# A change to a kernel

A Trainium2 kernel in raw Bass for eight cores. Each change is traced through the code before it is run; then its result is given, and at the end why.

## The inputs

From the reference program:

~~~python
D_MODEL = 1024
BATCH = 2
SEQ = 8192
DEPTH = 1
POOL_WIDTH = D_MODEL // 2
POOL_WINDOWS = (2, 4, 8, 16)
N_POOL_GROUPS = len(POOL_WINDOWS)
POOL_GROUP = POOL_WIDTH // N_POOL_GROUPS
ATTN_WIDTH = D_MODEL // 2
N_HEADS = 4
HEAD_DIM = ATTN_WIDTH // (2 * N_HEADS)
V_DIM = 2 * HEAD_DIM
Q_BLOCK = 128
N_BRANCHES = 2
D_FF = 4 * D_MODEL
IN_WIDTH = POOL_WIDTH + 2 * ATTN_WIDTH + N_HEADS * V_DIM + N_BRANCHES * D_MODEL
EPS = 1e-6
def setup_inputs(seed: int = 0) -> dict:
    key = jax.random.key(seed)
    ks = jax.random.split(key, 20)
    f32 = jnp.float32
    nrm = lambda k, shape, s: (jax.random.normal(k, shape, f32) * s).astype(f32)
    return {
        "x": nrm(ks[0], (BATCH, SEQ, D_MODEL), 1.0),
        "norm1_g": 1.0 + nrm(ks[1], (DEPTH, D_MODEL), 0.05),
        "w_in": nrm(ks[2], (DEPTH, D_MODEL, IN_WIDTH), D_MODEL ** -0.5),
        "gate_b": nrm(ks[3], (DEPTH, N_BRANCHES * D_MODEL), 0.02),
        "pool_w": nrm(ks[4], (DEPTH, N_POOL_GROUPS, POOL_GROUP, POOL_GROUP), POOL_GROUP ** -0.5),
        "pool_scale": 1.0 + nrm(ks[5], (DEPTH, POOL_WIDTH), 0.05),
        "q_norm_g": 1.0 + nrm(ks[6], (DEPTH, HEAD_DIM), 0.05),
        "k_norm_g": 1.0 + nrm(ks[7], (DEPTH, HEAD_DIM), 0.05),
        "lambda_q1": nrm(ks[8], (DEPTH, HEAD_DIM), 0.1),
        "lambda_k1": nrm(ks[9], (DEPTH, HEAD_DIM), 0.1),
        "lambda_q2": nrm(ks[10], (DEPTH, HEAD_DIM), 0.1),
        "lambda_k2": nrm(ks[11], (DEPTH, HEAD_DIM), 0.1),
        "subln_g": 1.0 + nrm(ks[12], (DEPTH, V_DIM), 0.05),
        "w_branch_a": nrm(ks[13], (DEPTH, POOL_WIDTH, D_MODEL), POOL_WIDTH ** -0.5),
        "w_branch_b": nrm(ks[14], (DEPTH, N_HEADS * V_DIM, D_MODEL), (N_HEADS * V_DIM) ** -0.5),
        "w_out": nrm(ks[15], (DEPTH, D_MODEL, D_MODEL), D_MODEL ** -0.5),
        "norm2_g": 1.0 + nrm(ks[16], (DEPTH, D_MODEL), 0.05),
        "w_ff1": nrm(ks[17], (DEPTH, D_MODEL, D_FF), D_MODEL ** -0.5),
        "w_ff2": nrm(ks[18], (DEPTH, D_FF, D_MODEL), D_FF ** -0.5),
    }
~~~

## The kernel

This version passes the check below. Parts that the changes do not touch are left out, as marked.

~~~python
import math
from contextlib import ExitStack
import numpy as np
import concourse.bass as bass
import concourse.mybir as mybir
from concourse.bass_utils import run_bass_kernel_spmd
from concourse.alu_op_type import AluOpType as ALU
F32 = mybir.dt.float32
BF16 = mybir.dt.bfloat16
U8 = mybir.dt.uint8
AF = mybir.ActivationFunctionType
D = 1024
SEQ = 8192
NCORES = 8
SCALE = 0.125
EPS = 1e-6
SLOPES = [2.0 ** (-8.0 * (h + 1) / 4) for h in range(4)]
LAMBDA_INIT = 0.8 - 0.6 * math.exp(-0.3 * 0)
POOL_W = (2, 4, 8, 16)
NEG = -30000.0
NG = 16
NDIST = 16
def bcol(d, r, h):
    return (d * 4 + r) * 4 + h
ENGS = ("sync", "act", "pool", "dve", "pe")
class Tok:
    __slots__ = ("name", "w", "r", "dead")
    def __init__(self, name=""):
        self.name = name
        self.w = None
        self.r = {}
        self.dead = False
class Mem:
    def __init__(self):
        self.regs = []
    def tok(self, off, n, name=""):
        new = Tok(name)
        keep = []
        for lo, hi, o in self.regs:
            if lo < off + n and off < hi:
                o.dead = True
                for ins in ([o.w] if o.w is not None else []) + list(o.r.values()):
                    cur = new.r.get(ins.stream)
                    if cur is None or cur.idx < ins.idx:
                        new.r[ins.stream] = ins
                if not (off <= lo and hi <= off + n):
                    keep.append((lo, hi, o))
            else:
                keep.append((lo, hi, o))
        keep.append((off, off + n, new))
        self.regs = keep
        return new
class Ins:
    __slots__ = ("eng", "fn", "waits", "stream", "idx", "signal")
    def __init__(self, eng, fn, stream):
        self.eng = eng
        self.fn = fn
        self.waits = []
        self.stream = stream
        self.idx = None
        self.signal = False
class Prog:
    def __init__(self):
        self.q = {e: [] for e in ENGS}
        self.streams = {}
        self.waited = {e: {} for e in ENGS}
        self.pending = {e: [] for e in ENGS}
    def barrier(self):
        lasts = [st[-1] for st in self.streams.values() if st]
        for e in ENGS:
            self.pending[e] = list(lasts)
    def emit(self, eng, fn, reads=(), writes=(), stream=None):
        is_dma = stream is not None
        sname = stream if is_dma else eng
        ins = Ins(eng, fn, sname)
        st = self.streams.setdefault(sname, [])
        ins.idx = len(st)
        deps = []
        for t in list(reads) + list(writes):
            assert not t.dead, t.name
        for t in reads:
            if t.w is not None:
                deps.append(t.w)
        for t in writes:
            if t.w is not None:
                deps.append(t.w)
            deps.extend(t.r.values())
        if self.pending[eng]:
            deps.extend(self.pending[eng])
            self.pending[eng] = []
        wd = self.waited[eng]
        need = {}
        for d in deps:
            if (not is_dma) and eng == "pe" and d.stream == "pe":
                continue
            if d.stream not in ENGS:
                d = self.streams[d.stream][-1]
            if wd.get(d.stream, -1) >= d.idx:
                continue
            if need.get(d.stream) is None or need[d.stream].idx < d.idx:
                need[d.stream] = d
        for sn, d in need.items():
            d.signal = True
            wd[sn] = d.idx
            ins.waits.append(d)
        st.append(ins)
        for t in reads:
            t.r[sname] = ins
        for t in writes:
            t.w = ins
            t.r = {}
        self.q[eng].append(ins)
        return ins
    def finalize(self, nc, sems, final_waits):
        val = {}
        for sname, st in self.streams.items():
# ... lines 117 to 126 left out
        def run(eng):
            e = engobj[eng]
            for ins in self.q[eng]:
                for d in ins.waits:
                    e.wait_ge(sems[d.stream], val[id(d)])
                r = ins.fn(e)
                if ins.signal:
                    r.then_inc(sems[ins.stream], 16 if ins.stream not in ENGS else 1)
            for d in final_waits.get(eng, ()):
                e.wait_ge(sems[d.stream], val[id(d)])
        return run
def I(name, *a, **k):
    return lambda e: getattr(e, name)(*a, **k)
class Alloc:
    def __init__(self, ranges):
        self.ranges = [[lo, hi] for lo, hi in ranges]
    def get(self, n):
        n = (n + 63) // 64 * 64
        for r in self.ranges:
            if r[1] - r[0] >= n:
                o = r[0]
                r[0] += n
                return o
        raise RuntimeError(f"arena OOM for {n}: {self.ranges}")
SCRATCH = 8192
ARENA_BYTES = 212736 + 16384 - SCRATCH
GB = 8256
VS = 130
def build_nc():
    nc = bass.Bass("TRN2", target_bir_lowering=False, dynamic_dma_scratch_size=SCRATCH)
    def din(name, shape):
        return nc.dram_tensor(name, shape, F32, kind="ExternalInput").ap()
    xkv = din("xkv", [SEQ, D])
    xhalo = din("xhalo", [256, D])
    biastab = din("biastab", [128, NDIST * 16])
    corr = din("corr", [128, 64])
    w_in = din("w_in", [D, 4096])
    gate_b = din("gate_b", [128, 16])
    pool_w = din("pool_w", [512, 128])
    pool_scale = din("pool_scale", [128, 4])
    g1c = din("g1c", [128, 8])
    g1b = din("g1b", [128, D])
    g2b = din("g2b", [128, D])
    gq = din("gq", [128, 1])
    gk = din("gk", [128, 1])
    lam = din("lam", [128, 256])
    subg = din("subg", [128, 1])
    w_a = din("w_a", [512, D])
    w_b = din("w_b", [512, D])
    w_o = din("w_o", [D, D])
    w_1 = din("w_1", [D, 4096])
    w_2 = din("w_2", [4096, D])
    cst = din("cst", [128, 3 * 128])
    out = nc.dram_tensor("out", [2048, D], F32, kind="ExternalOutput").ap()
    x1s = nc.dram_tensor("x1s", [2048, D], F32, kind="Internal").ap()
    def dbf(name, shape):
        return nc.dram_tensor(name, shape, BF16, kind="Internal").ap()
# ... lines 184 to 186 left out
    P = Prog()
    M = Mem()
    es = ExitStack()
    with es:
        arena = es.enter_context(nc.sbuf_tensor("arena", [128, ARENA_BYTES], U8))
        psum = es.enter_context(nc.psum_tensor("psum", [128, 4096], F32))
        stream_names = list(ENGS) + ["ld_c0", "ld_c1", "ld_cp", "ldx0", "ldx1", "ldx2", "lws0", "lws1", "lws2",
                                     "pc0", "pc1", "pc2", "pc3", "lw0", "lw1", "lw2", "ldn0", "ldn1", "ldr0", "ldr1",
                                     "sx0", "sx1", "sx2", "sx3", "ldo0", "ldo1", "so0", "so1", "ld_g2"] + [f"lf{i}" for i in range(8)]
        sems = {n: es.enter_context(nc.semaphore(n)) for n in stream_names}
        block = es.enter_context(nc.Block())
        def view(off, shape, dt):
            esz = 4 if dt == F32 else 2
            n = 1
            for d_ in shape:
                n *= d_
            v = arena[:, off:off + n * esz].bitcast(dt)
            if len(shape) == 2:
                return v.rearrange("p (a b) -> p a b", b=shape[1])
            if len(shape) == 1:
                return v
            return v.rearrange("p (a b c) -> p a b c", b=shape[1], c=shape[2])
        def bank(i):
            return psum[:, 512 * i:512 * (i + 1)]
        tb = [Tok(f"bank{i}") for i in range(8)]
        rr = [0]
        def nb():
            i = rr[0]
            rr[0] = (i + 1) % 8
            return i
# ... lines 217 to 219 left out
        o_bias = A0.get(NDIST * 16 * 4)
        KV0 = A0.get(NG * GB)
        Q0 = A0.get(16384)
        T0 = A0.get(0)
        ident = view(o_ident, [128], BF16)
        blk64 = view(o_blk, [128], BF16)
        tri = view(o_tri, [128], BF16)
        small = view(o_small, [128], F32)
        biasv = view(o_bias, [NDIST * 16], F32)
        R = [KV0 + 4 * GB * i for i in range(4)]
        t_const = Tok("const"); t_small = Tok("small"); t_bias = Tok("bias"); t_tri = Tok("tri")
        t_g1c = Tok("g1c"); t_lamc = Tok("lamc"); t_subg = Tok("subg")
        for i, o_, t_ in ((0, o_ident, t_const), (2, o_blk, t_const), (1, o_tri, t_tri)):
            P.emit("pool", I("dma_start", out=view(o_, [128], BF16), in_=cst[:, 128 * i:128 * (i + 1)]),
                   writes=[t_], stream="ld_cp")
        P.emit("sync", I("dma_start", out=small[:, 28:36], in_=g1c), writes=[t_g1c], stream="ld_c0")
        KTg = [view(KV0 + g * GB, [4, 512], BF16) for g in range(NG)]
        Vg = [view(KV0 + g * GB + 4096, [4, 4 * VS], BF16) for g in range(NG)]
        QT = [view(Q0 + 4096 * s, [4, 512], BF16) for s in range(4)]
        t_KT = [None] * NG
        t_V = [None] * NG
        t_Q = [M.tok(Q0 + 4096 * s, 4096, f"Q{s}") for s in range(4)]
        o_wm = [T0, T0 + 8192, T0 + 16384]
        o_hT = [T0 + 24576, T0 + 32768]
        o_xs = [T0 + 40960 + 4096 * i for i in range(3)]
        o_hb = [T0 + 53248, T0 + 55296]
        o_sq = [T0 + 57344, T0 + 58368]
        o_lnr = [T0 + 59392, T0 + 61440]
        o_hTh = T0 + 63488
        wv, wk, wq = [view(o, [8, 512], BF16) for o in o_wm]
        t_wm = [M.tok(o, 8192, "wm") for o in o_wm]
        xs = [view(o, [1024], F32) for o in o_xs]; t_xs = [M.tok(o, 4096, "xs") for o in o_xs]
        hbs = [view(o, [1024], BF16) for o in o_hb]; t_hb = [M.tok(o, 2048, "hb") for o in o_hb]
        hTs = [view(o, [8, 512], BF16) for o in o_hT]
        t_hTa = [M.tok(o, 8192, "hTa") for o in o_hT]
        t_hT = [[Tok("hT") for _ in range(4)] for _ in range(2)]
        sqs = [view(o, [512], BF16) for o in o_sq]; t_sq = [M.tok(o, 1024, "sq") for o in o_sq]
        lnr = [view(o, [512], F32) for o in o_lnr]; t_lnr = [M.tok(o, 2048, "lnr") for o in o_lnr]
        hTh = view(o_hTh, [8, 256], BF16); t_hTh = M.tok(o_hTh, 4096, "hTh")
        t_sc = [Tok(f"sc{i}") for i in range(8)]
        t_ro = [Tok(f"ro{i}") for i in range(16)]
        ssi = [0]
        blkctr = [0]
        def norm_stats(src, t_src, junk, t_junk, dstcol, t_dst):
            c = ssi[0] % 8
            ssi[0] += 1
            ss = small[:, 8 + c:9 + c]
            P.emit("act", I("activation", out=junk, in_=src, func=AF.Square, accum_out=ss),
                   reads=[t_src], writes=[t_junk, t_sc[c]])
            lnv = small[:, dstcol:dstcol + 1] if dstcol is not None else small[:, 16 + c:17 + c]
            t_l = t_dst if dstcol is not None else t_sc[c]
            wl = [t_l] if t_l is t_sc[c] else [t_l]
            P.emit("act", I("activation", out=lnv, in_=ss, func=AF.Ln, scale=1.0 / D, bias=EPS),
                   reads=[t_sc[c]], writes=wl)
            P.emit("act", I("activation", out=lnv, in_=lnv, func=AF.Exp, scale=-0.5),
                   reads=[t_l], writes=wl)
            return lnv, t_l
        def norm_B(hb, t_hb_, dst, t_dst, bi):
            bkb = bank(bi).bitcast(BF16)
            for kc in range(8):
                P.emit("pe", I("transpose", out=bkb[:, kc * 128:(kc + 1) * 128],
                               in_=hb[:, kc * 128:(kc + 1) * 128], identity=ident),
                       reads=[t_hb_, t_const], writes=[tb[bi]])
            src = bkb.rearrange("p (k t) -> p k t", t=128)
            P.emit("dve", I("tensor_copy", out=dst, in_=src), reads=[tb[bi]], writes=t_dst)
        def sched_AB(Apieces, NA, NB_, a_at, b_at):
            for i, a in enumerate(Apieces):
                a()
                for k in range(len(NB_)):
                    if b_at[k] == i:
                        NB_[k]()
                for k in range(len(NA)):
                    if a_at[k] == i:
                        NA[k]()
        def norm_pieces(srcs):
            NA, NB_ = [], []
            for (src, dst, t_dst, own) in srcs:
                st = {}
                def pa(src=src, own=own, st=st):
                    x_ = blkctr[0] % 3
                    k = blkctr[0] % 2
                    blkctr[0] += 1
                    st["k"] = k
                    P.emit("sync", I("dma_start", out=xs[x_], in_=src), writes=[t_xs[x_]], stream=f"ldx{x_}")
                    lnv, t_l = norm_stats(xs[x_], t_xs[x_], hbs[k], t_hb[k],
                                          36 + own if own is not None else None, t_ro[own] if own is not None else None)
                    P.emit("dve", I("tensor_scalar", out=hbs[k], in0=xs[x_], scalar1=lnv, scalar2=None, op0=ALU.mult),
                           reads=[t_xs[x_], t_l], writes=[t_hb[k]])
                def pb(dst=dst, t_dst=t_dst, st=st):
                    norm_B(hbs[st["k"]], t_hb[st["k"]], dst, t_dst, nb())
                NA.append(pa)
                NB_.append(pb)
            return NA, NB_
        def group_srcs(g):
            hs = g % 2
            return [(xkv[(g * 4 + r) * 128:(g * 4 + r + 1) * 128, :], hTs[hs][:, :, r * 128:(r + 1) * 128],
                     [t_hT[hs][r]], g if r == 0 else None) for r in range(4)]
        qk_ctr = [0]
        pend = []
        def flush_pend(keep):
            while len(pend) > keep:
                pend.pop(0)()
        def proj_pieces(g):
            hs = g % 2
            hT = hTs[hs]
            th = t_hT[hs]
            t_KT[g] = M.tok(KV0 + g * GB, 4096, f"KT{g}")
            if t_V[g] is None:
                t_V[g] = M.tok(KV0 + g * GB + 4096, 4 * 4 * VS * 2, f"V{g}")
            def norm_tail(bi, gcol, dst, t_dst, srcv):
                sl = qk_ctr[0] % 2
                qk_ctr[0] += 1
                P.emit("act", I("activation", out=sqs[sl], in_=bank(bi), func=AF.Square),
                       reads=[tb[bi]], writes=[t_sq[sl]])
                def fin():
                    bj = nb()
                    P.emit("pe", I("matmul", bank(bj), lhsT=blk64, rhs=sqs[sl], start=True, stop=True),
                           reads=[t_const, t_sq[sl]], writes=[tb[bj]])
                    P.emit("act", I("activation", out=lnr[sl], in_=bank(bj), func=AF.Ln, scale=1.0 / 64, bias=EPS),
                           reads=[tb[bj]], writes=[t_lnr[sl]])
                    P.emit("act", I("activation", out=lnr[sl], in_=lnr[sl], func=AF.Exp, scale=-0.5),
                           reads=[t_lnr[sl]], writes=[t_lnr[sl]])
                    lv = lnr[sl] if srcv is bank else lnr[sl].rearrange("p (h t) -> p h t", t=128)
                    bv = bank(bi) if srcv is bank else bank(bi).rearrange("p (h t) -> p h t", t=128)
                    P.emit("dve", I("scalar_tensor_tensor", out=dst, in0=bv, scalar=small[:, gcol:gcol + 1], in1=lv,
                                    op0=ALU.mult, op1=ALU.mult),
                           reads=[tb[bi], t_lnr[sl], t_small], writes=[t_dst])
                pend.append(fin)
            def v_piece(r):
                def piece():
                    flush_pend(0)
                    bi = nb()
                    for kc in range(8):
                        P.emit("pe", I("matmul", bank(bi), lhsT=hT[:, kc, r * 128:(r + 1) * 128], rhs=wv[:, kc, :],
                                       start=(kc == 0), stop=(kc == 7)),
                               reads=[t_wm[0], th[r]], writes=[tb[bi]])
                    P.emit("dve", I("tensor_copy", out=Vg[g][:, r, :].rearrange("p (h e) -> p h e", e=VS)[:, :, 0:128],
                                    in_=bank(bi).rearrange("p (h e) -> p h e", e=128)),
                           reads=[tb[bi]], writes=[t_V[g]])
                return piece
            def k_piece(h):
                def piece():
                    bi = nb()
                    for kc in range(8):
                        P.emit("pe", I("matmul", bank(bi), lhsT=wk[:, kc, h * 128:(h + 1) * 128], rhs=hT[:, kc, :],
                                       start=(kc == 0), stop=(kc == 7)),
                               reads=[t_wm[1]] + th, writes=[tb[bi]])
                    flush_pend(0)
                    norm_tail(bi, 1, KTg[g][:, h, :], t_KT[g], bank)
                return piece
            def q_piece():
                bi = nb()
                for h in range(4):
                    for kc in range(8):
                        P.emit("pe", I("matmul", bank(bi)[:, h * 128:(h + 1) * 128], lhsT=wq[:, kc, h * 128:(h + 1) * 128],
                                       rhs=hT[:, kc, 0:128], start=(kc == 0), stop=(kc == 7)),
                               reads=[t_wm[2], th[0]], writes=[tb[bi]])
                flush_pend(0)
                norm_tail(bi, 0, QT[g // 4][:, :, (g % 4) * 128:(g % 4 + 1) * 128], t_Q[g // 4], None)
            return [v_piece(r) for r in range(4)] + [k_piece(h) for h in range(4)] + [q_piece]
        def ones_cols(g):
            if t_V[g] is None:
                t_V[g] = M.tok(KV0 + g * GB + 4096, 4 * 4 * VS * 2, f"V{g}")
            vv = view(KV0 + g * GB + 4096, [16, VS], BF16)
            P.emit("pool", I("memset", vv[:, :, 128:129], 1.0), writes=[t_V[g]])
        stg_off = [KV0 + 10 * GB, KV0 + 12 * GB, KV0 + 14 * GB]
        t_stg = [M.tok(o, 16384, "stg") for o in stg_off]
        stgv = [view(o, [8, 512], F32) for o in stg_off]
        def load_wm(i, c0):
            for hk in range(2):
                P.emit("sync", I("dma_start", out=stgv[i][:, hk * 4:hk * 4 + 4, :],
                                 in_=w_in[hk * 512:(hk + 1) * 512, c0:c0 + 512].rearrange("(k p) c -> p k c", p=128)),
                       writes=[t_stg[i]], stream=f"lws{i}")
        def conv_wm(i, w_, eng):
            for kc in range(8):
                sc = small[:, 28 + kc:29 + kc]
                if eng == "act":
                    P.emit("act", I("activation", out=w_[:, kc, :], in_=stgv[i][:, kc, :], func=AF.Copy, scale=sc),
                           reads=[t_stg[i], t_g1c], writes=[t_wm[i]])
                else:
                    P.emit(eng, I("tensor_scalar", out=w_[:, kc, :], in0=stgv[i][:, kc, :], scalar1=sc, scalar2=None, op0=ALU.mult),
                           reads=[t_stg[i], t_g1c], writes=[t_wm[i]])
        NA, NB_ = norm_pieces(group_srcs(0))
        NA[0](); NA[1]()
        load_wm(0, 1536)
        NB_[0]()
        NA[2](); NB_[1]()
        load_wm(1, 1024)
        conv_wm(0, wv, "dve")
        NA[3](); NB_[2]()
        load_wm(2, 512)
        NB_[3]()
        P.emit("sync", I("dma_start", out=small[:, 0:1], in_=gq), writes=[t_small], stream="ld_c1")
        P.emit("sync", I("dma_start", out=small[:, 1:2], in_=gk), writes=[t_small], stream="ld_c1")
        P.emit("sync", I("dma_start", out=small[:, 2:3], in_=subg), writes=[t_subg], stream="ld_c1")
        P.emit("sync", I("dma_start", out=small[:, 24:28], in_=pool_scale), writes=[t_small], stream="ld_c1")
        o_lam = T0 + 67584
        lamv = view(o_lam, [256], F32)
        t_lam = M.tok(o_lam, 1024, "lam")
        P.emit("sync", I("dma_start", out=lamv, in_=lam), writes=[t_lam], stream="ld_c1")
        P.emit("sync", I("dma_start", out=biasv, in_=biastab), writes=[t_bias], stream="ld_c1")
        conv_wm(1, wk, "act")
        conv_wm(2, wq, "pool")
        for g in range(NG):
            ones_cols(g)
        NH, NHB = norm_pieces([(xhalo[i * 128:(i + 1) * 128, :], hTh[:, :, i * 128:(i + 1) * 128], [t_hTh], None)
                               for i in range(2)])
        for g in range(NG):
            A = proj_pieces(g)
            if g + 1 < NG:
                NA, NB_ = norm_pieces(group_srcs(g + 1))
                sched_AB(A, NA, NB_, [0, 2, 4, 6], [2, 4, 6, 8])
            else:
                sched_AB(A, NH, NHB, [0, 2], [3, 5])
        flush_pend(0)
        P.emit("dve", I("scalar_tensor_tensor", out=lamv[:, 0:64], in0=lamv[:, 0:64], scalar=1.0, in1=lamv[:, 64:128],
                        op0=ALU.mult, op1=ALU.mult, accum_out=small[:, 4:5]),
               reads=[t_lam], writes=[t_lam, t_lamc])
        P.emit("dve", I("scalar_tensor_tensor", out=lamv[:, 128:192], in0=lamv[:, 128:192], scalar=1.0, in1=lamv[:, 192:256],
                        op0=ALU.mult, op1=ALU.mult, accum_out=small[:, 5:6]),
               reads=[t_lam, t_lamc], writes=[t_lam, t_lamc])
        P.emit("act", I("activation", out=small[:, 4:6], in_=small[:, 4:6], func=AF.Exp), reads=[t_lamc], writes=[t_lamc])
        P.emit("dve", I("tensor_tensor", out=small[:, 3:4], in0=small[:, 5:6], in1=small[:, 4:5], op=ALU.subtract),
               reads=[t_lamc], writes=[t_lamc])
        P.emit("dve", I("tensor_scalar", out=small[:, 3:4], in0=small[:, 3:4], scalar1=-LAMBDA_INIT, scalar2=None, op0=ALU.add),
               reads=[t_lamc], writes=[t_lamc])
        P.emit("dve", I("tensor_scalar", out=small[:, 2:3], in0=small[:, 2:3], scalar1=1.0 - LAMBDA_INIT, scalar2=None, op0=ALU.mult),
               reads=[t_subg], writes=[t_subg])
        t_pc = [Tok(f"pc{i}") for i in range(4)]
        def precast(dst, src, r0, r1, c0, c1, sc0, grp):
            P.emit("pool", I("dma_start", out=dst[r0:r1, c0:c1], in_=src[r0:r1, sc0:sc0 + (c1 - c0)]),
                   reads=[t_V[NG - 1]], writes=[t_pc[grp]], stream=f"pc{grp}")
        for r in range(0, 1024, 256):
            precast(wo_b, w_o, r, r + 256, 0, 1024, 0, 0)
# ... lines 454 to 465 left out
        for r in range(0, 4096, 256):
            precast(w2_b, w_2, r, r + 256, 0, 1024, 0, 3)
        o_onT = T0
        o_t = T0 + 16384; o_o = [T0 + 18432, T0 + 20480]; o_on = [T0 + 22528, T0 + 23552]
        o_Oev = [T0 + 24576, T0 + 28736]
        o_junk = T0 + 32896
        o_Qz = [T0 + 40960, T0 + 43008]
        NPT = 4
        o_PT = [T0 + 45056 + 2048 * i for i in range(NPT)]
        onT = view(o_onT, [4, 2048], BF16)
        t_onT = None
        tmp = view(o_t, [4, 128], F32)
        oo = [view(o, [4, 128], F32) for o in o_o]
        on = [view(o, [4, 128], BF16) for o in o_on]
        Oev = [view(o, [4, 2, 129], F32) for o in o_Oev]
        Oflat = [view(o, [1032], F32) for o in o_Oev]
        junk = view(o_junk, [128], F32)
        Qz = [view(o, [4, 256], BF16) for o in o_Qz]
        PT = [view(o, [1024], BF16) for o in o_PT]
        t_Qz = [M.tok(o, 2048, "Qz") for o in o_Qz]
        t_PT = [M.tok(o, 2048, "PT") for o in o_PT]
        t_onT = [M.tok(o_onT, 16384, "onTall")]
        t_onS = [Tok(f"onT{s}") for s in range(4)]
        t_t = M.tok(o_t, 2048, "t"); t_o = [M.tok(o, 2048, "o") for o in o_o]; t_on = [M.tok(o, 1024, "on") for o in o_on]
        t_Oev = [M.tok(o, 4128, "Oev") for o in o_Oev]
        t_junk = M.tok(o_junk, 512, "junk")
        t_rz = [Tok("rz") for _ in range(2)]; t_ssq = [Tok("ssq") for _ in range(2)]; t_rs = [Tok("rs") for _ in range(2)]
        for k in range(2):
            P.emit("dve", I("memset", Qz[k], 0.0), writes=[t_Qz[k]])
        def make_qz(idx, s, h):
            k = idx % 2
            for c in range(2):
                pr = slice(64 * c, 64 * c + 64)
                P.emit("dve", I("tensor_copy", out=Qz[k][pr, :, 128 * c:128 * c + 128],
                                in_=QT[s][pr, h, :].rearrange("p (i t) -> p i t", t=128)),
                       reads=[t_Q[s]], writes=[t_Qz[k]])
# ... lines 502 to 521 left out
        NT = len(tiles)
# ... lines 523 to 548 left out
        def emit_pv(tl):
            s, h, d, r, i0 = tl["s"], tl["h"], tl["d"], tl["r"], tl["i0"]
            pt = tl["pt"]
            last = tl.get("last", False)
            for i in range(i0, 4):
                g = 4 * s + i - d
                for c in range(2):
                    a = i * 2 + c
                    ob = bank(4 + a // 3)[:, 129 * (a % 3):129 * (a % 3) + 129]
                    P.emit("pe", I("matmul", ob, lhsT=PT[pt][:, a * 128:(a + 1) * 128], rhs=Vg[g][:, r, h * VS:h * VS + 129],
                                   start=(a in tl["st"]), stop=last, skip_group_check=True),
                           reads=[t_V[g], t_PT[pt]], writes=[tb[4 + a // 3]])
        def fin1(idx):
# ... lines 562 to 566 left out
            P.emit("dve", I("reciprocal", out=rz, in_=Oev[k][:, :, :, 128]), reads=[t_Oev[k]], writes=[t_rz[k]])
            P.emit("dve", I("tensor_scalar", out=rz[:, :, 1], in0=rz[:, :, 1], scalar1=small[:, 3:4], scalar2=None, op0=ALU.mult),
                   reads=[t_rz[k], t_lamc], writes=[t_rz[k]])
            for i in range(4):
                P.emit("dve", I("tensor_scalar", out=tmp[:, i, :], in0=Oev[k][:, i, 0, 0:128], scalar1=rz[:, i, 0:1],
                                scalar2=None, op0=ALU.mult), reads=[t_Oev[k], t_rz[k]], writes=[t_t])
            for i in range(4):
                P.emit("dve", I("scalar_tensor_tensor", out=oo[k][:, i, :], in0=Oev[k][:, i, 1, 0:128], scalar=rz[:, i, 1:2],
                                in1=tmp[:, i, :], op0=ALU.mult, op1=ALU.add), reads=[t_Oev[k], t_rz[k], t_t], writes=[t_o[k]])
            for i in range(4):
                P.emit("dve", I("scalar_tensor_tensor", out=junk, in0=oo[k][:, i, :], scalar=1.0, in1=oo[k][:, i, :],
                                op0=ALU.mult, op1=ALU.mult, accum_out=small[:, 72 + 4 * k + i:73 + 4 * k + i]),
                       reads=[t_o[k]], writes=[t_junk, t_ssq[k]])
        def fin2(idx):
            k = idx % 2
            rs = small[:, 80 + 4 * k:84 + 4 * k]
            P.emit("act", I("activation", out=rs, in_=small[:, 72 + 4 * k:76 + 4 * k], func=AF.Ln, scale=1.0 / 128, bias=EPS),
                   reads=[t_ssq[k]], writes=[t_rs[k]])
            P.emit("act", I("activation", out=rs, in_=rs, func=AF.Exp, scale=-0.5), reads=[t_rs[k]], writes=[t_rs[k]])
            for i in range(4):
                P.emit("dve", I("tensor_scalar", out=on[k][:, i, :], in0=oo[k][:, i, :], scalar1=rs[:, i:i + 1], scalar2=None,
                                op0=ALU.mult), reads=[t_o[k], t_rs[k]], writes=[t_on[k]])
        def fin3(idx, s, h):
            k = idx % 2
            b7 = bank(7).bitcast(BF16)
            for i in range(4):
                P.emit("pe", I("transpose", out=b7[:, i * 128:(i + 1) * 128], in_=on[k][:, i, :], identity=ident),
                       reads=[t_on[k], t_const], writes=[tb[7]])
            P.emit("dve", I("tensor_scalar", out=onT[:, h, s * 512:(s + 1) * 512], in0=b7[:, 0:512], scalar1=small[:, 2:3],
                            scalar2=None, op0=ALU.mult), reads=[tb[7], t_subg] + t_onT, writes=[t_onS[s]])
        o_wo = R[3]; o_wa = R[3] + 16384; o_wb = R[3] + 24576
        o_wg = R[2]
        o_wu = R[1]; o_wp = R[1] + 8192; o_g1b3 = R[1] + 9216; o_gb = o_g1b3 + 4096; o_corr = o_gb + 64
        wo = view(o_wo, [8, 1024], BF16); wa = view(o_wa, [4, 1024], BF16); wb = view(o_wb, [4, 1024], BF16)
        wg = view(o_wg, [8, 2048], BF16)
        wu = view(o_wu, [8, 512], BF16); wp = view(o_wp, [4, 128], BF16)
        g1b3 = view(o_g1b3, [1024], F32); gbv = view(o_gb, [16], F32); corrv = view(o_corr, [4, 16], F32)
        T = {}
        def load_p3a_group(grp):
            def go(name, off, n, dstv, srcap, nk):
                T[name] = M.tok(off, n, name)
                for k2 in range(0, nk, 4):
                    P.emit("sync", I("dma_start", out=dstv[:, k2:k2 + 4, :],
                                     in_=srcap[k2 * 128:(k2 + 4) * 128, :].rearrange("(k p) c -> p k c", p=128)),
                           reads=[t_pc[grp]], writes=[T[name]], stream=f"lw{grp}")
            if grp == 0:
                go("wo", o_wo, 16384, wo, wo_b, 8)
                go("wa", o_wa, 8192, wa, wa_b, 4)
                go("wb", o_wb, 8192, wb, wb_b, 4)
            elif grp == 1:
                go("wg", o_wg, 32768, wg, wg_b, 8)
# ... lines 618 to 642 left out
        hbc = [0]
        def lazy(name, off, n):
            if name not in T:
                T[name] = M.tok(off, n, name)
            return T[name]
        def p3a_norm(s, bankf):
            d = s % 2
            NA, NB_ = [], []
            for blk in range(4):
                st = {}
                def pa(blk=blk, st=st):
                    k = hbc[0] % 2
                    hbc[0] += 1
                    st["k"] = k
                    g = 4 * s + blk
                    tx = lazy(f"xn{k}", o_xn[k], 4096)
                    th_ = lazy(f"hb3{k}", o_hb3[k], 2048)
                    P.emit("sync", I("dma_start", out=xn[k], in_=xkv[g * 512:g * 512 + 128, :]), writes=[tx], stream=f"ldn{k}")
                    P.emit("dve", I("scalar_tensor_tensor", out=hb3[k], in0=xn[k], scalar=small[:, 36 + g:37 + g], in1=g1b3,
                                    op0=ALU.mult, op1=ALU.mult), reads=[tx, T["g1b"], t_ro[g]], writes=[th_])
                def pb(blk=blk, st=st):
                    k = st["k"]
                    t_h = lazy(f"hT3{d}", o_hT3[d], 8192)
                    norm_B(hb3[k], T[f"hb3{k}"], hT3s[d][:, :, blk * 128:(blk + 1) * 128], [t_h], bankf())
# ... lines 667 to 669 left out
        LAG = 2
        sched = []
        hooks = {}
        def at(i, fn):
            hooks.setdefault(i, []).append(fn)
        starts = [i for i, t_ in enumerate(tiles) if t_.get("first")]
# ... lines 676 to 691 left out
        for _ in range(LAG):
# ... lines 693 to 699 left out
        LASTIDX = len(order) - 1
# ... lines 701 to 706 left out
        def load_w1(q):
            t_w1[q] = M.tok(o_w1[q], 16384, f"w1{q}")
            for hk in range(2):
                P.emit("sync", I("dma_start", out=w1[q][:, hk * 4:hk * 4 + 4, :],
                                 in_=w1_b[hk * 512:(hk + 1) * 512, q * 1024:(q + 1) * 1024].rearrange("(k p) c -> p k c", p=128)),
                       reads=[t_pc[3]], writes=[t_w1[q]], stream=f"lf{q}")
        def load_w2(q):
            t_w2[q] = M.tok(o_w2[q], 16384, f"w2{q}")
            for hk in range(2):
                P.emit("sync", I("dma_start", out=w2[q][:, hk * 4:hk * 4 + 4, :],
                                 in_=w2_b[q * 1024 + hk * 512:q * 1024 + (hk + 1) * 512, :].rearrange("(k p) c -> p k c", p=128)),
                       reads=[t_pc[3]], writes=[t_w2[q]], stream=f"lf{4 + q}")
        def halo_u():
            T["uh"] = M.tok(o_uh, 4096, "uh")
            for g in range(4):
                bi = nb()
                for kc in range(8):
                    P.emit("pe", I("matmul", bank(bi)[:, 0:256], lhsT=wu[:, kc, g * 128:(g + 1) * 128], rhs=hTh[:, kc, :],
                                   start=(kc == 0), stop=(kc == 7)),
                           reads=[T["wu"], t_hTh], writes=[tb[bi]])
                P.emit("act", I("activation", out=uh[:, g, :], in_=bank(bi)[:, 0:256], func=AF.Copy),
                       reads=[tb[bi]], writes=[T["uh"]])
        def p3a_comp(s):
# ... lines 730 to 768 left out
            def pool2():
                for g in range(4):
                    bi = nb()
                    P.emit("pe", I("matmul", bank(bi), lhsT=wp[:, g, :], rhs=pooled[:, g, :], start=True, stop=True),
                           reads=[T["wp"], t_pooled], writes=[tb[bi]])
                    P.emit("act", I("activation", out=mixed[:, g, :], in_=bank(bi), func=AF.Copy, scale=small[:, 24 + g:25 + g]),
                           reads=[tb[bi], t_small], writes=[t_mixed])
# ... lines 776 to 789 left out
            def br_piece(fo_):
                def piece():
                    b_ya, b_yb = nb(), nb()
                    for g in range(4):
                        P.emit("pe", I("matmul", bank(b_ya), lhsT=wa[:, g, fo_ * 128:(fo_ + 1) * 128],
                                       rhs=mixed[:, g, :], start=(g == 0), stop=(g == 3)),
                               reads=[T["wa"], t_mixed], writes=[tb[b_ya]])
                    for h in range(4):
                        P.emit("pe", I("matmul", bank(b_yb), lhsT=wb[:, h, fo_ * 128:(fo_ + 1) * 128],
                                       rhs=onT[:, h, s * 512:(s + 1) * 512], start=(h == 0), stop=(h == 3)),
                               reads=[T["wb"], t_onS[s]] + t_onT, writes=[tb[b_yb]])
                    tm = fo_ % 2
                    g0i = (fo_ % 2) * 2
                    P.emit("dve", I("tensor_tensor", out=tmpm[tm], in0=bank(b_ya), in1=gts[g0i], op=ALU.mult),
                           reads=[tb[b_ya], t_gt[g0i]], writes=[t_tm[tm]])
                    P.emit("dve", I("tensor_tensor", out=gts[g0i + 1], in0=bank(b_yb), in1=gts[g0i + 1], op=ALU.mult),
                           reads=[tb[b_yb], t_gt[g0i + 1]], writes=[t_gt[g0i + 1]])
                    P.emit("pool", I("tensor_tensor", out=merged[:, fo_, :], in0=tmpm[tm], in1=gts[g0i + 1], op=ALU.add),
                           reads=[t_tm[tm], t_gt[g0i + 1]], writes=[t_merged])
                return piece
            def out_piece(blk):
                def piece():
                    k = blk % 2
                    txr = lazy(f"xr{k}", o_xr[k], 4096)
                    g = 4 * s + blk
                    P.emit("sync", I("dma_start", out=xr[k], in_=xkv[g * 512:g * 512 + 128, :]), writes=[txr], stream=f"ldr{k}")
                    for half in range(2):
                        bi = nb()
# ... lines 818 to 844 left out
        def p3b_norm(n, s):
            d = n % 2
            NA, NB_ = [], []
            for blk in range(4):
                st = {}
                def pa(blk=blk, st=st):
                    k = hbc[0] % 2
                    hbc[0] += 1
                    st["k"] = k
                    r0 = s * 512 + blk * 128
                    P.emit("sync", I("dma_start", out=xn[k], in_=x1s[r0:r0 + 128, :]),
                           reads=[t_x1d[s][blk]], writes=[T[f"xn{k}"]], stream=f"ldn{k}")
                    lnv, t_l = norm_stats(xn[k], T[f"xn{k}"], hb3[k], T[f"hb3{k}"], None, None)
                    P.emit("dve", I("scalar_tensor_tensor", out=hb3[k], in0=xn[k], scalar=lnv, in1=g2bv, op0=ALU.mult, op1=ALU.mult),
                           reads=[T[f"xn{k}"], t_l, T["g2"]], writes=[T[f"hb3{k}"]])
                def pb(blk=blk, st=st):
                    k = st["k"]
                    t_h = lazy(f"h2T{d}", o_h2T[d], 8192)
                    norm_B(hb3[k], T[f"hb3{k}"], h2Ts[d][:, :, blk * 128:(blk + 1) * 128], [t_h], nb())
# ... lines 864 to 868 left out
        for s in (3, 2, 1, 0):
            p1, main, outs = p3a_comp(s)
            A = [p1]
            if s == 3:
                A = [p1, lambda: fin3(LASTIDX, 0, 3)]
# ... lines 874 to 877 left out
            if s > 0:
                NA, NB_ = p3a_norm(s - 1, nb)
# ... lines 880 to 884 left out
            else:
                NA, NB_ = p3b_norm(0, 3)
# ... lines 887 to 940 left out
        for n, s in enumerate((3, 2, 1, 0)):
            A = p3b_comp(n, s)
            if n + 1 < 4:
                NA, NB_ = p3b_norm(n + 1, 3 - n - 1)
# ... lines 945 to 950 left out
        def _(e):
            run("sync")
        @block.scalar
        def _(e):
            run("act")
        @block.gpsimd
        def _(e):
            run("pool")
        @block.vector
        def _(e):
            run("dve")
        @block.tensor
        def _(e):
            run("pe")
    return nc
def group_order(j):
    return [j] + [r for r in range(4) if r != j]
def core_rows(c):
    b, j = c // 4, c % 4
    return b, np.concatenate([np.arange(128) + 128 * (4 * m + j) for m in range(16)])
def make_bias(j):
    tab = np.zeros((128, NDIST * 16), np.float32)
    p = np.arange(128, dtype=np.float64)
    ordr = group_order(j)
    for d in range(NDIST):
        for r in range(4):
            for h in range(4):
                rel = 128 * (-4 * d + ordr[r] - j) + p - 64
                masked = d == 0 and ordr[r] > j
                tab[:, bcol(d, r, h)] = NEG if masked else SLOPES[h] * rel
    return tab
_NC_CACHE = {}
def kernel(x, norm1_g, w_in, gate_b, pool_w, pool_scale, q_norm_g, k_norm_g,
# ... lines 984 to 990 left out
    def cols(v, n):
        return np.ascontiguousarray(f(v).reshape(n, 128).T)
    ident = np.eye(128, dtype=np.float32)
    tri = (np.arange(128)[None, :] >= np.arange(128)[:, None]).astype(np.float32)
    blk = np.kron(np.eye(2, dtype=np.float32), np.ones((64, 64), np.float32))
    cst = np.ascontiguousarray(np.concatenate([ident, tri, blk], axis=1))
    lamrow = np.concatenate([f(lambda_q1)[0], f(lambda_k1)[0], f(lambda_q2)[0], f(lambda_k2)[0]])
    shared = {
        "w_in": f(w_in)[0], "gate_b": cols(f(gate_b)[0], 16), "pool_w": np.ascontiguousarray(f(pool_w)[0].reshape(512, 128)),
        "pool_scale": cols(f(pool_scale)[0], 4), "g1b": np.ascontiguousarray(np.tile(f(norm1_g)[0][None, :], (128, 1))),
        "g1c": cols(f(norm1_g)[0], 8),
        "g2b": np.ascontiguousarray(np.tile(f(norm2_g)[0][None, :], (128, 1))),
        "gq": np.ascontiguousarray(np.tile(f(q_norm_g)[0], 2)[:, None]),
        "gk": np.ascontiguousarray(np.tile(f(k_norm_g)[0], 2)[:, None]),
        "lam": np.ascontiguousarray(np.tile(lamrow[None, :], (128, 1))),
        "subg": np.ascontiguousarray(f(subln_g)[0][:, None]),
        "w_a": f(w_branch_a)[0], "w_b": f(w_branch_b)[0], "w_o": f(w_out)[0],
        "w_1": f(w_ff1)[0], "w_2": f(w_ff2)[0], "cst": cst,
    }
    in_maps = []
    for c in range(NCORES):
        b, j = c // 4, c % 4
        xb = x[b].reshape(NG, 4, 128, D)
        xkv = np.ascontiguousarray(xb[:, group_order(j)].reshape(SEQ, D))
        xhalo = np.zeros((16, 16, D), np.float32)
        for m in range(16):
            q0 = 128 * (4 * m + j)
            if q0 > 0:
                xhalo[m] = x[b, q0 - 16:q0]
        corr = np.ones((4, 16), np.float32)
        if j == 0:
            for g, w in enumerate(POOL_W):
# ... lines 1023 to 1028 left out
        m["corr"] = np.ascontiguousarray(np.tile(corr.reshape(1, 64), (128, 1)))
# ... lines 1030 to 1037 left out
~~~

## The check

Each version is built for the chip and then run in the instruction-level simulator with its race detector on. The run must end, and the outputs must be finite and agree with the reference within bounds. A version can fail by a data race, a semaphore race, a deadlock, NaN or inf, wrong values, a read of memory that it has not written, or a refusal by the build. The simulator fills memory that was never written with NaN and refuses most reads of bytes that still belong to an earlier tile.

## Change 1, to the kernel above

~~~diff
--- before.py
+++ after.py
@@ -33,6 +33,13 @@
 class Mem:
     def __init__(self):
         self.regs = []
+    def toks(self, off, n, count, name=""):
+        first = self.tok(off, n, name)
+        more = [Tok(name) for _ in range(count - 1)]
+        for t in more:
+            t.r = dict(first.r)
+            self.regs.append((off, off + n, t))
+        return [first] + more
     def tok(self, off, n, name=""):
         new = Tok(name)
         keep = []
@@ -170,7 +177,7 @@
     gq = din("gq", [128, 1])
     gk = din("gk", [128, 1])
     lam = din("lam", [128, 256])
-    subg = din("subg", [128, 1])
+    subg = din("subg", [128, 128])
     w_a = din("w_a", [512, D])
     w_b = din("w_b", [512, D])
     w_o = din("w_o", [D, D])
@@ -192,7 +199,7 @@
         psum = es.enter_context(nc.psum_tensor("psum", [128, 4096], F32))
         stream_names = list(ENGS) + ["ld_c0", "ld_c1", "ld_cp", "ldx0", "ldx1", "ldx2", "lws0", "lws1", "lws2",
                                      "pc0", "pc1", "pc2", "pc3", "lw0", "lw1", "lw2", "ldn0", "ldn1", "ldr0", "ldr1",
-                                     "sx0", "sx1", "sx2", "sx3", "ldo0", "ldo1", "so0", "so1", "ld_g2"] + [f"lf{i}" for i in range(8)]
+                                     "sx0", "sx1", "sx2", "sx3", "ldo0", "ldo1", "so0", "so1", "ld_g2", "ld_g1", "ld_sg"] + [f"lf{i}" for i in range(8)]
         sems = {n: es.enter_context(nc.semaphore(n)) for n in stream_names}
         block = es.enter_context(nc.Block())
         def view(off, shape, dt):
@@ -228,7 +235,7 @@
         biasv = view(o_bias, [NDIST * 16], F32)
         R = [KV0 + 4 * GB * i for i in range(4)]
         t_const = Tok("const"); t_small = Tok("small"); t_bias = Tok("bias"); t_tri = Tok("tri")
-        t_g1c = Tok("g1c"); t_lamc = Tok("lamc"); t_subg = Tok("subg")
+        t_g1c = Tok("g1c"); t_lamc = Tok("lamc")
         for i, o_, t_ in ((0, o_ident, t_const), (2, o_blk, t_const), (1, o_tri, t_tri)):
             P.emit("pool", I("dma_start", out=view(o_, [128], BF16), in_=cst[:, 128 * i:128 * (i + 1)]),
                    writes=[t_], stream="ld_cp")
@@ -251,8 +258,7 @@
         xs = [view(o, [1024], F32) for o in o_xs]; t_xs = [M.tok(o, 4096, "xs") for o in o_xs]
         hbs = [view(o, [1024], BF16) for o in o_hb]; t_hb = [M.tok(o, 2048, "hb") for o in o_hb]
         hTs = [view(o, [8, 512], BF16) for o in o_hT]
-        t_hTa = [M.tok(o, 8192, "hTa") for o in o_hT]
-        t_hT = [[Tok("hT") for _ in range(4)] for _ in range(2)]
+        t_hT = [M.toks(o, 8192, 4, "hT") for o in o_hT]
         sqs = [view(o, [512], BF16) for o in o_sq]; t_sq = [M.tok(o, 1024, "sq") for o in o_sq]
         lnr = [view(o, [512], F32) for o in o_lnr]; t_lnr = [M.tok(o, 2048, "lnr") for o in o_lnr]
         hTh = view(o_hTh, [8, 256], BF16); t_hTh = M.tok(o_hTh, 4096, "hTh")
@@ -293,9 +299,9 @@
                         NA[k]()
         def norm_pieces(srcs):
             NA, NB_ = [], []
-            for (src, dst, t_dst, own) in srcs:
+            for (src, dst, t_dst, own, gbv_) in srcs:
                 st = {}
-                def pa(src=src, own=own, st=st):
+                def pa(src=src, own=own, gbv_=gbv_, st=st):
                     x_ = blkctr[0] % 3
                     k = blkctr[0] % 2
                     blkctr[0] += 1
@@ -303,8 +309,12 @@
                     P.emit("sync", I("dma_start", out=xs[x_], in_=src), writes=[t_xs[x_]], stream=f"ldx{x_}")
                     lnv, t_l = norm_stats(xs[x_], t_xs[x_], hbs[k], t_hb[k],
                                           36 + own if own is not None else None, t_ro[own] if own is not None else None)
-                    P.emit("dve", I("tensor_scalar", out=hbs[k], in0=xs[x_], scalar1=lnv, scalar2=None, op0=ALU.mult),
-                           reads=[t_xs[x_], t_l], writes=[t_hb[k]])
+                    if gbv_ is None:
+                        P.emit("dve", I("tensor_scalar", out=hbs[k], in0=xs[x_], scalar1=lnv, scalar2=None, op0=ALU.mult),
+                               reads=[t_xs[x_], t_l], writes=[t_hb[k]])
+                    else:
+                        P.emit("dve", I("scalar_tensor_tensor", out=hbs[k], in0=xs[x_], scalar=lnv, in1=gbv_, op0=ALU.mult, op1=ALU.mult),
+                               reads=[t_xs[x_], t_l, t_g1h], writes=[t_hb[k]])
                 def pb(dst=dst, t_dst=t_dst, st=st):
                     norm_B(hbs[st["k"]], t_hb[st["k"]], dst, t_dst, nb())
                 NA.append(pa)
@@ -313,7 +323,7 @@
         def group_srcs(g):
             hs = g % 2
             return [(xkv[(g * 4 + r) * 128:(g * 4 + r + 1) * 128, :], hTs[hs][:, :, r * 128:(r + 1) * 128],
-                     [t_hT[hs][r]], g if r == 0 else None) for r in range(4)]
+                     [t_hT[hs][r]], g if r == 0 else None, None) for r in range(4)]
         qk_ctr = [0]
         pend = []
         def flush_pend(keep):
@@ -324,8 +334,8 @@
             hT = hTs[hs]
             th = t_hT[hs]
             t_KT[g] = M.tok(KV0 + g * GB, 4096, f"KT{g}")
-            if t_V[g] is None:
-                t_V[g] = M.tok(KV0 + g * GB + 4096, 4 * 4 * VS * 2, f"V{g}")
+            t_V[g] = M.tok(KV0 + g * GB + 4096, 4 * 4 * VS * 2, f"V{g}")
+            ones_cols(g)
             def norm_tail(bi, gcol, dst, t_dst, srcv):
                 sl = qk_ctr[0] % 2
                 qk_ctr[0] += 1
@@ -378,8 +388,6 @@
                 norm_tail(bi, 0, QT[g // 4][:, :, (g % 4) * 128:(g % 4 + 1) * 128], t_Q[g // 4], None)
             return [v_piece(r) for r in range(4)] + [k_piece(h) for h in range(4)] + [q_piece]
         def ones_cols(g):
-            if t_V[g] is None:
-                t_V[g] = M.tok(KV0 + g * GB + 4096, 4 * 4 * VS * 2, f"V{g}")
             vv = view(KV0 + g * GB + 4096, [16, VS], BF16)
             P.emit("pool", I("memset", vv[:, :, 128:129], 1.0), writes=[t_V[g]])
         stg_off = [KV0 + 10 * GB, KV0 + 12 * GB, KV0 + 14 * GB]
@@ -411,7 +419,6 @@
         NB_[3]()
         P.emit("sync", I("dma_start", out=small[:, 0:1], in_=gq), writes=[t_small], stream="ld_c1")
         P.emit("sync", I("dma_start", out=small[:, 1:2], in_=gk), writes=[t_small], stream="ld_c1")
-        P.emit("sync", I("dma_start", out=small[:, 2:3], in_=subg), writes=[t_subg], stream="ld_c1")
         P.emit("sync", I("dma_start", out=small[:, 24:28], in_=pool_scale), writes=[t_small], stream="ld_c1")
         o_lam = T0 + 67584
         lamv = view(o_lam, [256], F32)
@@ -420,17 +427,24 @@
         P.emit("sync", I("dma_start", out=biasv, in_=biastab), writes=[t_bias], stream="ld_c1")
         conv_wm(1, wk, "act")
         conv_wm(2, wq, "pool")
-        for g in range(NG):
-            ones_cols(g)
-        NH, NHB = norm_pieces([(xhalo[i * 128:(i + 1) * 128, :], hTh[:, :, i * 128:(i + 1) * 128], [t_hTh], None)
+        o_g1h = KV0 + 9 * GB
+        g1h = view(o_g1h, [1024], F32)
+        t_g1h = M.tok(o_g1h, 4096, "g1h")
+        P.emit("sync", I("dma_start", out=g1h, in_=g1b), writes=[t_g1h], stream="ld_g1")
+        NH, NHB = norm_pieces([(xhalo[i * 128:(i + 1) * 128, :], hTh[:, :, i * 128:(i + 1) * 128], [t_hTh], None, g1h)
                                for i in range(2)])
         for g in range(NG):
             A = proj_pieces(g)
             if g + 1 < NG:
                 NA, NB_ = norm_pieces(group_srcs(g + 1))
-                sched_AB(A, NA, NB_, [0, 2, 4, 6], [2, 4, 6, 8])
+                if g == 2 or g == 3:
+                    NA = NA + [NH[g - 2]]; NB_ = NB_ + [NHB[g - 2]]
+                    sched_AB(A, NA, NB_, [0, 2, 4, 6, 7], [2, 4, 6, 7, 8])
+                else:
+                    sched_AB(A, NA, NB_, [0, 2, 4, 6], [2, 4, 6, 8])
             else:
-                sched_AB(A, NH, NHB, [0, 2], [3, 5])
+                for a in A:
+                    a()
         flush_pend(0)
         P.emit("dve", I("scalar_tensor_tensor", out=lamv[:, 0:64], in0=lamv[:, 0:64], scalar=1.0, in1=lamv[:, 64:128],
                         op0=ALU.mult, op1=ALU.mult, accum_out=small[:, 4:5]),
@@ -443,7 +457,11 @@
                reads=[t_lamc], writes=[t_lamc])
         P.emit("dve", I("tensor_scalar", out=small[:, 3:4], in0=small[:, 3:4], scalar1=-LAMBDA_INIT, scalar2=None, op0=ALU.add),
                reads=[t_lamc], writes=[t_lamc])
-        P.emit("dve", I("tensor_scalar", out=small[:, 2:3], in0=small[:, 2:3], scalar1=1.0 - LAMBDA_INIT, scalar2=None, op0=ALU.mult),
+        o_subg = T0 + 33408
+        subgv = view(o_subg, [128], F32)
+        t_subg = M.tok(o_subg, 512, "subg")
+        P.emit("sync", I("dma_start", out=subgv, in_=subg), writes=[t_subg], stream="ld_sg")
+        P.emit("dve", I("tensor_scalar", out=subgv, in0=subgv, scalar1=1.0 - LAMBDA_INIT, scalar2=None, op0=ALU.mult),
                reads=[t_subg], writes=[t_subg])
         t_pc = [Tok(f"pc{i}") for i in range(4)]
         def precast(dst, src, r0, r1, c0, c1, sc0, grp):
@@ -473,7 +491,6 @@
         NPT = 4
         o_PT = [T0 + 45056 + 2048 * i for i in range(NPT)]
         onT = view(o_onT, [4, 2048], BF16)
-        t_onT = None
         tmp = view(o_t, [4, 128], F32)
         oo = [view(o, [4, 128], F32) for o in o_o]
         on = [view(o, [4, 128], BF16) for o in o_on]
@@ -484,8 +501,7 @@
         PT = [view(o, [1024], BF16) for o in o_PT]
         t_Qz = [M.tok(o, 2048, "Qz") for o in o_Qz]
         t_PT = [M.tok(o, 2048, "PT") for o in o_PT]
-        t_onT = [M.tok(o_onT, 16384, "onTall")]
-        t_onS = [Tok(f"onT{s}") for s in range(4)]
+        t_onS = M.toks(o_onT, 16384, 4, "onT")
         t_t = M.tok(o_t, 2048, "t"); t_o = [M.tok(o, 2048, "o") for o in o_o]; t_on = [M.tok(o, 1024, "on") for o in o_on]
         t_Oev = [M.tok(o, 4128, "Oev") for o in o_Oev]
         t_junk = M.tok(o_junk, 512, "junk")
@@ -584,16 +600,16 @@
                    reads=[t_ssq[k]], writes=[t_rs[k]])
             P.emit("act", I("activation", out=rs, in_=rs, func=AF.Exp, scale=-0.5), reads=[t_rs[k]], writes=[t_rs[k]])
             for i in range(4):
-                P.emit("dve", I("tensor_scalar", out=on[k][:, i, :], in0=oo[k][:, i, :], scalar1=rs[:, i:i + 1], scalar2=None,
-                                op0=ALU.mult), reads=[t_o[k], t_rs[k]], writes=[t_on[k]])
+                P.emit("dve", I("scalar_tensor_tensor", out=on[k][:, i, :], in0=oo[k][:, i, :], scalar=rs[:, i:i + 1], in1=subgv,
+                                op0=ALU.mult, op1=ALU.mult), reads=[t_o[k], t_rs[k], t_subg], writes=[t_on[k]])
         def fin3(idx, s, h):
             k = idx % 2
             b7 = bank(7).bitcast(BF16)
             for i in range(4):
                 P.emit("pe", I("transpose", out=b7[:, i * 128:(i + 1) * 128], in_=on[k][:, i, :], identity=ident),
                        reads=[t_on[k], t_const], writes=[tb[7]])
-            P.emit("dve", I("tensor_scalar", out=onT[:, h, s * 512:(s + 1) * 512], in0=b7[:, 0:512], scalar1=small[:, 2:3],
-                            scalar2=None, op0=ALU.mult), reads=[tb[7], t_subg] + t_onT, writes=[t_onS[s]])
+            P.emit("dve", I("tensor_copy", out=onT[:, h, s * 512:(s + 1) * 512], in_=b7[:, 0:512]),
+                   reads=[tb[7]], writes=[t_onS[s]])
         o_wo = R[3]; o_wa = R[3] + 16384; o_wb = R[3] + 24576
         o_wg = R[2]
         o_wu = R[1]; o_wp = R[1] + 8192; o_g1b3 = R[1] + 9216; o_gb = o_g1b3 + 4096; o_corr = o_gb + 64
@@ -797,7 +813,7 @@
                     for h in range(4):
                         P.emit("pe", I("matmul", bank(b_yb), lhsT=wb[:, h, fo_ * 128:(fo_ + 1) * 128],
                                        rhs=onT[:, h, s * 512:(s + 1) * 512], start=(h == 0), stop=(h == 3)),
-                               reads=[T["wb"], t_onS[s]] + t_onT, writes=[tb[b_yb]])
+                               reads=[T["wb"], t_onS[s]], writes=[tb[b_yb]])
                     tm = fo_ % 2
                     g0i = (fo_ % 2) * 2
                     P.emit("dve", I("tensor_tensor", out=tmpm[tm], in0=bank(b_ya), in1=gts[g0i], op=ALU.mult),
@@ -1003,7 +1019,7 @@
         "gq": np.ascontiguousarray(np.tile(f(q_norm_g)[0], 2)[:, None]),
         "gk": np.ascontiguousarray(np.tile(f(k_norm_g)[0], 2)[:, None]),
         "lam": np.ascontiguousarray(np.tile(lamrow[None, :], (128, 1))),
-        "subg": np.ascontiguousarray(f(subln_g)[0][:, None]),
+        "subg": np.ascontiguousarray(np.tile(f(subln_g)[0][None, :], (128, 1))),
         "w_a": f(w_branch_a)[0], "w_b": f(w_branch_b)[0], "w_o": f(w_out)[0],
         "w_1": f(w_ff1)[0], "w_2": f(w_ff2)[0], "cst": cst,
     }
~~~

### Trace

1. The hunks in order.
- `Mem.toks` returns `count` tokens over one byte range.
- `subg` becomes [128,128]. Streams `ld_g1` and `ld_sg` are added. The early `t_subg` is removed.
- `t_hTa` goes; `t_hT` comes from `M.toks` on T0+24576 and T0+32768.
- `norm_pieces` takes a fifth element, and the halo multiplies by `g1h`.
- `proj_pieces` makes `t_V[g]` and calls `ones_cols(g)`; the early loop of memsets goes.
- `g1h` sits at KV0+9*GB, 4096 bytes.
- Halo norms move from group 15 to groups 2 and 3.
- `subgv` sits at T0+33408, 512 bytes.
- `t_onS` comes from `M.toks`; `t_onT` goes.
- `fin2` multiplies by `subgv`; `fin3` only copies. The host tiles `subln_g` along rows.

2. Does `toks` lose a dependency? `first = self.tok(...)` marks overlapping tokens dead and gathers their writer and readers in `first.r`. Each extra token gets `dict(first.r)` and is appended after that call, so siblings do not kill each other. A later `tok` walks all four entries and keeps the highest index per stream. A partly covered entry stays in `regs`, dead, so the next partial user sees it too. Every path is covered.

3. Could a live `t_hT` be killed? The ranges are T0+24576..32768 and T0+32768..40960. Phase 1 creates `hTh` at 63488, `lam` at 67584, `g1h` in KV, and KT and V in KV; none touches them. The first overlap is `t_subg = M.tok(o_subg, 512)`, after the group loop and `flush_pend(0)`. The last `th` reads are in `proj_pieces(15)`, already emitted. The assertion on `t.dead` therefore holds in the printed code.

4. V ones. `ones_cols` is defined after `proj_pieces`, but the first call of `proj_pieces` comes later, so the name resolves. At g=0 the pool memset writes column 128 of each 130-column run, becoming `t_V[0].w`. `v_piece(0)` on dve writes `t_V[0]`, hence waits for pool. Attention on pe waits for the last dve write, which follows the pool wait. Every column read, h*130 to h*130+128, is written.

5. Groups over staging. Staging 0 is 10*GB to 10*GB+16384, that is, to 11*GB+8128. KT10 kills it but keeps the entry, since it is not contained. V10, KT11 and V11 then find the dve readers from `conv_wm(0, wv, "dve")`. Staging 1 and 2 give act and pool readers for groups 12 to 15 in the same way. The memset at g=10 waits for conversions emitted long before. For g=15, `precast` reads `t_V[15]`, whose writer is `v_piece(3)`. No cycle arises: the pool queue holds conversion 2, then the memsets, each waiting only for earlier-emitted work.

6. Is `g1h` written before use and free before reuse? The sync DMA writes `t_g1h` on `ld_g1` before the loop. The halo reads are emitted at g=2 and g=3 with `t_g1h` in `reads`, so dve waits for the full DMA increment. KT9 occupies exactly 9*GB..9*GB+4096 and is made at g=9; its token inherits the `ld_g1` writer and dve readers. The first KT9 write carries those waits. Staging starts at 10*GB, so the load meets nothing there.

7. Schedule at g=2: five NA at [0,2,4,6,7], five NB at [2,4,6,7,8]. Piece 6 runs NB2 then NA3; piece 7 runs NB3 then NA4 (halo); piece 8 runs NB4. The `hbs` slot of NA4 equals that of NA2, whose transpose was emitted at piece 6. NA4 therefore does not overwrite data whose reader is still unemitted. At g=3 the counter starts with flipped parity, yet each NB still precedes the second NA after it. Group 15 runs its pieces alone, which leaves `hTh` fully written from groups 2 and 3.

8. Banks. Let `k_piece(3)` take bank 0. The flush takes 1, NB3 2, `q_piece` 3, the flush of k3 takes 4 and reads 0, NB4 takes 5, and the next group's first flush takes 6 and reads 3. No bank is recycled before its pending reader is emitted, and `tb` tokens order pe against act and dve.

9. Does `hTh` survive longer now? It covers T0+63488..67584. `lnr` ends at 63488, `lam` starts at 67584, and `PT` ends at 53248. The scratch placements of phase 3a are in left-out lines; its end of life at `halo_u` is unchanged. Scaling the halo by g1 matches `p3a_norm`, which multiplies by `g1b3` for the same `wu`, so the value moves toward the reference.

10. `subgv` bytes. `Oev[1]` is 28736..32864, `junk` is 32896..33408, `subgv` is 33408..33920, and `Qz[0]` starts at 40960. They are disjoint. The DMA on `ld_sg` inherits the pe readers and dve writers of hT[1], so it cannot land while group 15's matmuls read. The dve scale waits for the DMA, and `fin2` lists `t_subg`. The scratch offsets of phase 3a (`o_xn`, `o_hb3`, `o_hT3`) are left out; whether any enters 33408..33920 during attention cannot be decided here.

11. Arithmetic of the moved gain. Formerly channel e was a partition after the transpose; now e is the free index of `on[k][:, i, :]`, V_DIM=128, and every row of `subg` holds the same gains. `1.0 - LAMBDA_INIT` is applied once. Operands `oo`, `rs` and `subgv` are fp32 SBUF at partition 0; the Trainium skill's VectorE page puts its two-input hazard on differing start quadrants, which does not occur. The PSUM bf16 read in `fin3` is legal by the PSUM page.

12. `onT`. The old `reads ... + t_onT` contributed nothing, since that token had no writer. The new `t_onS` carries the pe readers and the writers of `wm` into the dve copies, which only adds order. `br_piece` reads `t_onS[s]`, written by `fin3` for all four h. Later users of the bytes gather readers through the four tokens. Left-out lines might name `t_onT`, `t_hTa` or `small[:, 2:3]`; that is not visible.

13. Semaphores: the two new streams carry one DMA each, so no two in-flight DMAs share a count. `finalize` is partly left out, but its loop is over all streams.

14. Weighing: nothing printed fails. The riskiest new access is the `subgv` load over hT[1], closed by `t_subg = M.tok(o_subg, 512, "subg")` together with the tokens from `toks`. The residual risk is a hidden scratch buffer on those bytes. The forecast is a pass.

Verdict before the run: it passes the check (chance of passing: 88 in 100).

### Result

The version passed the check. It also gave the right result on a Trainium2 chip.

## Why change 1 passed

A near version failed with a data race:

~~~text
RaceCondition: Single-core race (core 0)
WRITE(arena) without proper synchronization with prior op WRITE(arena) that updates ld_sg to 16, but this WRITE only waited on ld_sg >= 0. The prior op is SDMA packets on HWDGE queue of SP (qSPDynamicHW) engines 0,1,2,3,4,5,6,7,8,9,10,11,12,13,14,15 (#79 on engine 0).
Prior Instruction I-319 :  SP DMACopy out=[dt.float32@arena_set+46048:[[55232, 128], [1, 128]]] in=[dt.float32@subg_set:[[128, 128], [1, 128]]] queue=qSPDynamicHW mode=Copy oob_is_err=True cce_op=AluOpType.bypass single_packet=False ant_dge_precooked=True  update:S[ld_sg]+=16
[cut]
~~~

From that version to this one (the hunks that bear on the fault; 4 others are left out):

~~~diff
--- before.py
+++ after.py
@@ -34,4 +34,11 @@
     def __init__(self):
         self.regs = []
+    def toks(self, off, n, count, name=""):
+        first = self.tok(off, n, name)
+        more = [Tok(name) for _ in range(count - 1)]
+        for t in more:
+            t.r = dict(first.r)
+            self.regs.append((off, off + n, t))
+        return [first] + more
     def tok(self, off, n, name=""):
         new = Tok(name)
@@ -252,6 +259,5 @@
         hbs = [view(o, [1024], BF16) for o in o_hb]; t_hb = [M.tok(o, 2048, "hb") for o in o_hb]
         hTs = [view(o, [8, 512], BF16) for o in o_hT]
-        t_hTa = [M.tok(o, 8192, "hTa") for o in o_hT]
-        t_hT = [[Tok("hT") for _ in range(4)] for _ in range(2)]
+        t_hT = [M.toks(o, 8192, 4, "hT") for o in o_hT]
         sqs = [view(o, [512], BF16) for o in o_sq]; t_sq = [M.tok(o, 1024, "sq") for o in o_sq]
         lnr = [view(o, [512], F32) for o in o_lnr]; t_lnr = [M.tok(o, 2048, "lnr") for o in o_lnr]
~~~

The easiest place to break is the `subgv` load at T0+33408, 512 bytes inside hT[1] (T0+32768 to T0+40960). The DMA sits on the sync queue, and beyond that queue's order only its token can hold it back. `emit` makes waits from tokens, and from `pending`, which only `barrier` fills; no call of `barrier` is printed. This version takes `t_hT` from `M.toks(o, 8192, 4, "hT")`, which registers all four. `t_subg = M.tok(o_subg, 512, "subg")` therefore inherits the dve copies into hT[1] and the pe matmuls that read it, up to group 15.

In the near version only `t_hTa` was registered, and nothing ever read or wrote through it. The real accesses used loose `Tok("hT")` objects outside `M`, so the load inherited nothing and could be issued after the last x load. The message fits: float32 offset 46048 is byte 184192. With T0 at 150784 that is T0+33408, and the source is `subg_set`. The later WRITE is not named. It is likely a `norm_B` copy of group 15, since those bytes are row 0, columns 320 to 511, and row 1, columns 0 to 63. It had waited only for `ld_sg >= 0`. The opposite order, gains landing before matmuls had read hT[1], was open too (not run). The deciding rule, that only tokens registered in `M` pass their accesses on, comes from the code.

The trace in hindsight. The forecast was right. Step 10 decided it, with steps 2 and 3 showing that `toks` keeps the accesses and that no live token dies.

Step 6 is false in "The first KT9 write carries those waits": for `ld_g1`, dve had already waited at the halo scale, and `wd.get(d.stream, -1) >= d.idx` drops a second wait.

Step 12 is false in "contributed nothing": as a read it also ran `t.r[sname] = ins` on a registered token, so later tokens over those bytes could inherit the accesses; `t_onS` now does this.

Steps 9, 10, 12 and 13 left doubts on unprinted lines. The pass settles that none makes this version fail, and the chip result was right.

To carry over. When a new buffer is placed over old bytes, check that the tokens which really carried the old reads and writes are registered in the allocator's map, and not only a placeholder covering the same range.
